# A change to a kernel

A Trainium2 kernel in raw Bass. Each change is traced through the code before it is run; then its result is given, and at the end why.

## The inputs

From the reference program:

~~~python
D_MODEL = 1024
BATCH = 1
SEQ = 1024
DEPTH = 2
DEC_BATCH = 8
DEC_SEQ = 4
PAST_LEN = 4096
PAGE_SIZE = 128
N_HEADS = 8
HEAD_DIM = 64
N_KV_HEADS = 2
GROUP = N_HEADS // N_KV_HEADS
ATTN_W = N_HEADS * HEAD_DIM
KV_W = N_KV_HEADS * HEAD_DIM
CONV_W = D_MODEL - ATTN_W
CONV_K = 3
WINDOW = 128
BLOCK = 128
W_BUF = min(WINDOW, PAST_LEN)
ROPE_THETA = 10000.0
PLE_DIM = 256
EPS = 1e-6
SCALE = HEAD_DIM ** -0.5
NEG = -1e30
IN_W = 2 * ATTN_W + 2 * KV_W + 4 * CONV_W
SPLITS = (ATTN_W, ATTN_W + KV_W, ATTN_W + 2 * KV_W, 2 * ATTN_W + 2 * KV_W,
          2 * ATTN_W + 2 * KV_W + CONV_W, 2 * ATTN_W + 2 * KV_W + 2 * CONV_W,
          2 * ATTN_W + 2 * KV_W + 3 * CONV_W)
kernel_name = "hymba_swa_sink_shortconv_ple_step"
_drawn_inputs = setup_inputs
def setup_inputs(seed: int = 0) -> dict:
    key = jax.random.key(seed)
    ks = jax.random.split(key, 18)
    f32 = jnp.float32
    n = lambda k, s, sc: jax.random.normal(k, s, f32) * sc
    return {
        "x_prompt": n(ks[0], (BATCH, SEQ, D_MODEL), 1.0),
        "x_sample": n(ks[1], (DEC_BATCH, DEC_SEQ, D_MODEL), 1.0),
        "cache_k": n(ks[2], (DEPTH, DEC_BATCH, W_BUF, N_KV_HEADS, HEAD_DIM), 1.0),
        "cache_v": n(ks[3], (DEPTH, DEC_BATCH, W_BUF, N_KV_HEADS, HEAD_DIM), 1.0),
        "state_conv": n(ks[4], (DEPTH, DEC_BATCH, CONV_K - 1, CONV_W), 1.0),
        "p_prompt": n(ks[5], (DEPTH, BATCH, SEQ, PLE_DIM), 1.0),
        "p_sample": n(ks[6], (DEPTH, DEC_BATCH, DEC_SEQ, PLE_DIM), 1.0),
        "g_norm": 1.0 + n(ks[7], (DEPTH, D_MODEL), 0.05),
        "w_in": n(ks[8], (DEPTH, D_MODEL, IN_W), D_MODEL ** -0.5),
        "sinks": n(ks[9], (DEPTH, N_HEADS), 0.5),
        "conv_w": n(ks[10], (DEPTH, CONV_K, CONV_W), CONV_K ** -0.5),
        "w_out": n(ks[11], (DEPTH, D_MODEL, D_MODEL), D_MODEL ** -0.5),
        "w_pg": n(ks[12], (DEPTH, D_MODEL, D_MODEL), D_MODEL ** -0.5),
        "w_pp": n(ks[13], (DEPTH, PLE_DIM, D_MODEL), PLE_DIM ** -0.5),
        "g_final": 1.0 + n(ks[14], (D_MODEL,), 0.05),
    }
def setup_inputs(seed=0):
    import zlib
    import numpy as np
    out = dict(_drawn_inputs(seed))
    spreads = {}
    factors = {'sinks': 8.0}
    for name, (base, spread) in spreads.items():
        noise = np.random.default_rng([zlib.crc32(name.encode()), seed]).standard_normal(out[name].shape)
        drawn = base * np.exp(spread * noise) if base else spread * noise
        out[name] = __import__('jax').numpy.asarray(drawn.astype(out[name].dtype))
    for name, factor in factors.items():
        out[name] = (out[name] * factor).astype(out[name].dtype)
    return out
~~~

## The kernel

This version passes the check below. Parts that the changes do not touch are left out, as marked.

~~~python
from contextlib import ExitStack
import concourse.bass as bass
from concourse import mybir
F32 = mybir.dt.float32
F32R = mybir.dt.float32r
U32 = mybir.dt.uint32
ALU = mybir.AluOpType
ACT = mybir.ActivationFunctionType
AX = mybir.AxisListType
P = 128
NEG = -1e30
EPS = 1e-6
def hybrid_trunk(nc, x_prompt, x_sample, cache_k, cache_v, state_conv, p_prompt, p_sample, g_norm, w_in,
                 sinks, conv_w, w_out, w_pg, w_pp, g_final, rope_cos, rope_sin, decode_mask,
                 y_prompt, y_sample, new_k_prompt, new_v_prompt, new_conv_prompt,
                 new_k_sample, new_v_sample, new_conv_sample):
    DEPTH, D = g_norm.shape
    SEQ = x_prompt.shape[1]
    DB, DS, _ = x_sample.shape
    NS = DB * DS
    T = SEQ + NS
    KT = D // P
    NCH = 3
    CH = T // NCH
    NB = SEQ // P
    PLE = p_prompt.shape[3]
    KP = PLE // P
    HD = cache_k.shape[4]
    H = sinks.shape[1]
    G = H // 2
    WB = cache_k.shape[2]
    CW = conv_w.shape[2]
    SCALE = float(HD) ** -0.5
    AW = H * HD
    LASTB = T - P
    assert T == NCH * CH and CH <= 512 and KT == 8 and HD == 64 and WB == P and G == 4 and CW == 4 * P
    C_Q, C_K, C_V = 0, AW, AW + P
    C_GA = AW + 2 * P
    C_BG, C_CG, C_HC, C_GC = (C_GA + AW + i * CW for i in range(4))
    A_TILES = [("k", 0, C_K)] + [("q", t, C_Q) for t in range(4)] + [("v", 0, C_V)]
# ... lines 41 to 43 left out
    NA = len(A_TILES)
    A_SLOTS, B_SLOTS = NCH * NA, NCH * KT
    GROUPS = A_SLOTS + B_SLOTS + 2 * B_SLOTS
    FT = NA + 2 * KT
    BCAST, KC_TURN, SC_TURN, QPACK, V_TURN = (3, 2), 7, 8, 17, 19
    D0, AT0 = 20, 26
    TAILS = 70
    NU = 2 * NB + 2
    P_LOADS, P_TURNS = (1, 4, 6), (2, 4, 6)
    def start_of(u):
        return AT0 + 12 * u // 5
    def at_slot(slot, **after):
        return [u for u in range(2 * NB) for d in after.values() if start_of(u) + d == slot]
    def decode_at(slot, d):
        return [g for g in range(2) if D0 + 3 * g + d == slot]
    def count(l, u):
        return l * NU + 2 + u
    def owned(l, c):
        return l * (2 * NB + 1) + 1 + 2 * min(NB, -(-(c + 1) * CH // P))
    def loads_of(w):
        f = w % FT
        if f < NA:
            return 2 if A_TILES[f][0] in ("q", "ga") else 1
        return 3 if f < NA + KT else 2
    def loaded_count(w):
        return 16 * sum(loads_of(i) for i in range(w % 2, w + 1, 2))
    def last_group(w):
        l, f = divmod(w, FT)
        if f < NA + KT:
            return l * GROUPS + NCH * f + NCH - 1
        return l * GROUPS + A_SLOTS + B_SLOTS + 2 * (NCH * (f - NA - KT) + NCH) - 1
    def uses(bank, g):
        return (g + 3 - bank) // 4
    def gates(l, kind, j, c):
        return l * B_SLOTS + (0 if kind == "gc" else 4 * NCH) + NCH * j + c + 1
    def exps(l, u):
        return l * (10 * NB + 4) + 4 + 5 * (u + 1)
    NSQ = B_SLOTS - NCH
    NTAIL = 5 + 2 * DS
    CONSTS = 16 * (1 + DEPTH * 4)
    with ExitStack() as ctx:
        at = [nc.sbuf_base + (-nc.sbuf_base) % 32]
        def place(name, shape, dtype, offset=None):
            n = 4
            for s in shape[1:]:
                n *= s
            if offset is None:
                offset = at[0]
                at[0] += n + (-n) % 32
            return nc.alloc_sbuf_tensor_at(name, shape, dtype, offset=offset), offset
        act, raw, rot, qps, vsa, kcT, vc, pw = [], [], [], [], [], [], [], []
        for i in range(2):
# ... lines 96 to 101 left out
            vsa.append(place(f"vsa{i}", [P, NB // 2, 2, 2, HD], F32R, lo + 4 * T)[0])
            kcT.append(place(f"kcT{i}", [P, DB, P], F32, lo + 4 * T + 4096)[0])
            vc.append(place(f"vc{i}", [P, DB, P], F32, lo + 4 * T + 8192)[0])
            pw.append(place(f"pw{i}", [P, 2, 8, P], F32R, lo + 4 * T + 4096)[0])
            if i == 0:
                xfin, _ = place("xfin", [P, KT, T], F32, off)
            else:
                xnat, _ = place("xnat", [P, NB + 1, D], F32, off)
        stage, _ = place("stage", [P, 2, KT + KP, P], F32)
        ws, _ = place("ws", [P, 2, 2, KT + KP, P], F32R)
        kT, off = place("kT", [P, T], F32)
        vsb, _ = place("vsb", [P, NB // 2, 2, 2, HD], F32R)
        vsmp, _ = place("vsmp", [P, P], F32)
        cosT, cos_at = place("cosT", [P, T], F32)
        sinT, _ = place("sinT", [P, T], F32)
        qst, _ = place("qst", [P, 2, G, P], F32R, cos_at)
        kst, _ = place("kst", [P, 2, 2, 2 * P], F32R, cos_at + 2 * G * P * 4)
        pT, _ = place("pT", [P, 2, KP, T], F32R, off)
        rb, _ = place("rb", [P, T], F32)
        up, off = place("up", [P, 2 + SEQ], F32)
        vraw, _ = place("vraw", [P, T], F32, off)
        us, _ = place("us", [P, DB, 2 + DS], F32)
        acc, _ = place("acc", [P, T], F32, off)
        yc, off = place("yc", [P, (NB + 1) * P], F32)
        diag, _ = place("diag", [P, NB + 1, P], F32, off)
        tmp, _ = place("tmp", [P, 2, CH], F32)
        gate, _ = place("gate", [P, 2, CH], F32)
        comb, _ = place("comb", [P, 4, P], F32)
        ptcp, _ = place("ptcp", [P, 2, 4 * P], F32)
        prev_mask, _ = place("prev_mask", [P, P], F32)
        vlast, _ = place("vlast", [P, P], F32)
        ident, _ = place("ident", [P, P], F32)
        ones, _ = place("ones", [P, P], F32)
        dmask, _ = place("dmask", [P, P + NS + G], F32)
        scT, _ = place("scT", [P, 4, 2 * DB], F32)
        utail, _ = place("utail", [P, 4, 2 + NS], F32)
        gT, _ = place("gT", [P, DEPTH + 1, KT], F32)
        cwT, _ = place("cwT", [P, DEPTH, 3, 4], F32)
        sink, _ = place("sink", [P, DEPTH, H], F32)
        sinkd, _ = place("sinkd", [P, DEPTH, 2], F32)
        nsink, _ = place("nsink", [P, DEPTH, H + 2], F32)
        st, _ = place("st", [P, 8, 4], F32)
        nr, _ = place("nr", [P, 7, NB + 1], F32)
        neg, _ = place("neg", [P, 1], F32)
# ... lines 146 to 149 left out
        def v_of(m, b, g):
            half = vsa[m] if b < NB // 2 else vsb
            return half[:, b % (NB // 2), g, :, :].rearrange("p h d -> p (h d)")
        ytmp = yc[:, 0:T].rearrange("p (c n) -> p c n", c=NCH)
        pn = ptcp[:].rearrange("p a n -> p (a n)").rearrange("p (b n) -> p b n", b=4)
        def psum(name, shape):
            return ctx.enter_context(nc.psum_tensor(name, shape, F32))
        ring = psum("ring", [P, 4, 512])
        aux = psum("aux", [P, 4, 512])
        pS = aux[:, 0:2, :].rearrange("p a n -> p (a n)")
        pT1 = aux[:, 2, :]
        pO = aux[:, 3, :]
        x_turns = [aux[:, 0:2, :], aux[:, 2:4, :], ring[:, 2:4, :]]
        y_turns = [pS] + [ring[:, i:i + 2, :].rearrange("p a n -> p (a n)") for i in (0, 2)]
        PARTS = ((0, 5), (5, NB + 1))
        REST = 2 * (NB + 1)
        Y_OF = ((0, 3, 5, 7), (1, 2, 4, 6, 8))
        def y_stored(b):
            e = 0 if b in Y_OF[0] else 1
            return y_ready[e], Y_OF[e].index(b) + 1
        pS4 = pS.rearrange("p (h n) -> p h n", h=4)
        names = """const_made g_in consts_in x_turned x_hi x_sq x_lo
            loaded0 loaded1 w_scaled w_hi w_lo w_used group_done free0 free1 free2 free3
# ... lines 173 to 179 left out
        S = {n: ctx.enter_context(nc.semaphore(n)) for n in names}
        const_made, consts_in = S["const_made"], S["consts_in"]
        loaded = [S["loaded0"], S["loaded1"]]
        free = [S[f"free{i}"] for i in range(4)]
        y_ready = [S["y_ready0"], S["y_ready1"]]
        x_in = [ctx.enter_context(nc.semaphore(f"x_in{b}")) for b in range(NB + 1)]
        group_done, w_hi, w_lo, w_used, w_scaled = (S[n] for n in ("group_done", "w_hi", "w_lo", "w_used", "w_scaled"))
        def cols(c):
            return slice(c * CH, (c + 1) * CH)
        def xblock(b):
            return (b * P, P) if b < NB else (SEQ, NS)
        block = ctx.enter_context(nc.Block())
        @block.sync
        def _(sp):
            for l in range(DEPTH):
                for f in range(FT):
                    w = l * FT + f
                    s = w % 2
                    if w == 1:
                        for b in range(0, NB, 2):
                            sp.dma_start(xnat[:, b, :], x_prompt[0, b * P:(b + 1) * P, :]).then_inc(x_in[b], 16)
                        sp.dma_start(xnat[P - NS:P, NB, :], x_sample.rearrange("b s d -> (b s) d")).then_inc(x_in[NB], 16)
                    if w >= 2:
                        sp.wait_ge(w_lo, w - 1)
# ... lines 204 to 238 left out
                    if f == (1 if l else 2):
                        if l == 0:
                            sp.wait_ge(S["x_turned"], NB + 1)
                        else:
                            sp.wait_ge(group_done, l * GROUPS)
                            sp.wait_ge(S["tail_out"], 16 * NTAIL * l)
                        mx = 1 - l % 2
# ... lines 246 to 265 left out
                        else:
                            sp.dma_start(pn[0:NS, 0, :], p_sample[l].rearrange("b s n -> (b s) n"))\
                              .then_inc(S["p_in"], 16)
            for b in range(NB + 1):
                sp.wait_ge(*y_stored(b))
                if b < NB:
                    sp.dma_start(y_prompt[0, b * P:(b + 1) * P, :], xnat[:, b, :]).then_inc(S["y_out"], 16)
                else:
                    sp.dma_start(y_sample.rearrange("b s d -> (b s) d"), xnat[P - NS:P, b, :]).then_inc(S["y_out"], 16)
            sp.wait_ge(S["y_out"], 16 * (NB + 1))
            sp.wait_ge(S["cache_out"], 16 * 2 * DEPTH)
            sp.wait_ge(S["tail_out"], 16 * NTAIL * DEPTH)
        @block.gpsimd
        def _(pool):
            pool.memset(ident[:], 0.0).then_inc(S["pool_step"], 1)
            pool.memset(prev_mask[:], 1.0).then_inc(S["pool_step"], 1)
            pool.wait_ge(S["pool_step"], 2)
            pool.affine_select(out=ident[:], in_=ident[:], compare_op=ALU.not_equal, fill=1.0, base=0,
                               pattern=[[-1, P]], channel_multiplier=1).then_inc(const_made, 1)
            pool.affine_select(out=prev_mask[:], in_=prev_mask[:], compare_op=ALU.is_gt, fill=0.0, base=0,
                               pattern=[[1, P]], channel_multiplier=-1).then_inc(const_made, 1)
            pool.memset(ones[:], 1.0).then_inc(const_made, 1)
            pool.memset(neg[:], NEG).then_inc(const_made, 1)
            pool.memset(nr[:, 6, NB:NB + 1], 1.0).then_inc(const_made, 1)
            pool.wait_ge(S["g_in"], 16)
            def mask(l, u):
                n = l * (2 * NB - 2) + u - 2
                halves = pw[1 - l % 2]
                pool.wait_ge(S["pl_done"], l * 2 * NB + u + 1)
                pool.affine_select(out=halves[:, 0], in_=halves[:, 1], compare_op=ALU.is_ge, fill=0.0, base=0,
                                   pattern=[[0, 8], [1, P]], channel_multiplier=-1).then_inc(S["masked"], 1)
                pool.wait_ge(S["masked"], 2 * n + 1)
                pool.affine_select(out=halves[:, 1], in_=halves[:, 1], compare_op=ALU.is_gt, fill=0.0, base=0,
                                   pattern=[[0, 8], [-1, P]], channel_multiplier=1).then_inc(S["masked"], 1)
            def masks(l, f, parts):
                for part in parts:
                    for u in at_slot(NCH * (f - 2) + part, split=5):
                        if u >= 2:
                            mask(l, u)
            for l in range(DEPTH):
                for f in range(FT):
                    w = l * FT + f
                    s, n = w % 2, KT if f < NA + KT else KT + KP
                    pool.wait_ge(loaded[s], loaded_count(w))
                    if f < NA:
                        for k in range(0, n, 2):
                            part = stage[:, s, k:k + 2, :]
                            scaled = nc.gpsimd.tensor_tensor(part, part, gT[:, l, k:k + 2].rearrange("p (k a) -> p k a", a=1)
                                                             .to_broadcast([P, 2, P]), ALU.mult)
                        scaled.then_inc(w_scaled, 1)
                    masks(l, f, (1, 2, 3))
                    pool.wait_ge(w_hi, w + 1)
                    for k in range(0, n, 2):
                        rest = nc.gpsimd.tensor_tensor(ws[:, s, 1, k:k + 2, :], stage[:, s, k:k + 2, :],
                                                       ws[:, s, 0, k:k + 2, :].bitcast(F32), ALU.subtract)
                    rest.then_inc(w_lo, 1)
        @block.tensor
        def _(pe):
            def group(g, w, x, tiles, cs, waits=None, last=None):
                out = ring[:, g % 4, 0:CH]
                if g >= 4:
                    pe.wait_ge(free[g % 4], g // 4)
                n = len(tiles)
                for i, (kw, kx) in enumerate(tiles):
                    if waits:
                        pe.wait_ge(*waits(i))
                    for wp, xp in ((0, 0), (0, 1), (1, 0)):
                        mm = nc.tensor.matmul(out, ws[:, w % 2, wp, kw, :], x[:, xp, kx, cs],
                                              start=(i == 0 and wp == 0 and xp == 0), stop=(i == n - 1 and wp == 1))
                mm.then_inc(group_done, 1)
            def scores(l, u):
                b, g = u // 2, u % 2
                n = l * 2 * NB + u + 1
                pe.wait_ge(S["scores_taken"], count(l, u))
                pe.wait_ge(S["qk_hi"], 3 * n)
                pe.wait_ge(S["qk_lo"], 3 * n)
                keys = slice(0, P if b == 0 else 2 * P)
                for t in range(G):
                    for part in range(2):
                        mm = nc.tensor.matmul(pS4[:, t, keys], qst[:, g, t, :], kst[:, g, part, keys],
                                              start=(part == 0), stop=(part == 1))
                mm.then_inc(S["scores_done"], 1)
            def turn(l, u):
                pe.wait_ge(S["probs_ready"], count(l, u) + 1)
                pe.wait_ge(S["pl_done"], l * 2 * NB + u)
                for t in range(4):
                    mm = nc.tensor.transpose(pT1[:, t * P:(t + 1) * P], combs[u % 2][:, t, :], ident[:])
                mm.then_inc(S["p_turned"], 1)
# ... lines 354 to 367 left out
            def decode_cache(l, g):
                rows = slice(g * HD, (g + 1) * HD)
                mx = 1 - l % 2
                pe.wait_ge(S["q_packed"], l + 1)
                pe.wait_ge(S["kc_taken"], l + 1)
                pe.wait_ge(S["v_taken"], 2 * (l + 1))
                pe.wait_ge(S["v_lo"], 2 * (l + 1))
                pe.wait_ge(S["scores_taken"], l * NU + g)
                for i in range(DB):
                    mm = nc.tensor.matmul(pS[:, i * G * DS:(i + 1) * G * DS], kcT[mx][rows, i, :],
                                          qps[mx][rows, i, :, :].rearrange("p a b -> p (a b)"), start=True, stop=True)
                mm.then_inc(S["dcache_done"], 1)
            def decode_scores(l, g):
                rows = slice(g * HD, (g + 1) * HD)
                pe.wait_ge(S["dcache_taken"], 2 * l + g + 1)
                nc.tensor.transpose(pS[:, 512:512 + P], skt, ident[:])
                mm = nc.tensor.matmul(pS[:, 512 + P:512 + P + NS], qps[1 - l % 2][rows].rearrange("p a b c -> p (a b c)"),
                                      kT[rows, SEQ:T], start=True, stop=True)
                mm.then_inc(S["scores_done"], 1)
            def decode_turn(l, g):
                pe.wait_ge(S["probs_ready"], l * NU + g + 1)
                pe.wait_ge(S["pt_taken"], 4 * l + 2 * g)
                pe.wait_ge(S["pl_done"], l * 2 * NB)
                flat = comb[:].rearrange("p a n -> p (a n)")
                nc.tensor.transpose(pT1[:, 0:P], flat[:, 0:P], ident[:])
                mm = nc.tensor.transpose(pT1[0:NS, P:2 * P], flat[:, P:P + NS], ident[:])
                mm.then_inc(S["p_turned"], 1)
# ... lines 395 to 401 left out
                                 skip_group_check=True)
                for i in range(DB):
                    r = slice(i * G * DS, (i + 1) * G * DS)
                    mm = nc.tensor.matmul(pO[rows, r], vc[1 - l % 2][:, i, rows], ptcp[:, 0, r], start=False,
                                          stop=(i == DB - 1), skip_group_check=True)
                mm.then_inc(S["pv_done"], 1)
            def norm_sums(acc_ready, more=False):
                pe.wait_ge(S["acc_done"], acc_ready)
                for b in range(NB + 1):
                    t0 = b * P if b < NB else LASTB
                    mm = nc.tensor.matmul(pT1[:, b:b + 1], acc[:, t0:t0 + P], ones[:, 0:1], start=True, stop=True)
                if not more:
                    mm.then_inc(S["ss_done"], 1)
            def last_sums(part):
                pe.wait_ge(S["sq_out"], DEPTH * B_SLOTS - 1 + part)
                for b in range(*PARTS[part]):
                    t0 = b * P if b < NB else LASTB
                    mm = nc.tensor.matmul(pT1[:, REST + b:REST + b + 1], yc[:, t0:t0 + P], ones[:, 0:1], start=True,
                                          stop=True)
                mm.then_inc(S["ss_done"], 1)
            def broadcast(l):
                pe.wait_ge(S["diag_done"], l + 1)
                for b in range(NB):
                    mm = nc.tensor.matmul(pS[:, b * P:(b + 1) * P], ones[:], diag[:, b, :], start=True, stop=True)
                    if b == 3:
                        mm.then_inc(S["bcast_done"], 1)
                mm = nc.tensor.matmul(pO[:, 0:P], ones[:], diag[:, NB, :], start=True, stop=True)
                mm.then_inc(S["bcast_done"], 1)
            def turn_x(b):
                n = xblock(b)[1]
                pe.wait_ge(x_in[b], 16)
                if b >= 3:
                    pe.wait_ge(S["x_lo"], b - 2)
                for k in range(KT):
                    mm = nc.tensor.transpose(x_turns[b % 3][:, k // 4, (k % 4) * P:(k % 4) * P + n],
                                             xnat[P - n:P, b, k * P:(k + 1) * P], ident[P - n:P, P - n:P])
                mm.then_inc(S["x_turned"], 1)
            pe.wait_ge(const_made, 5)
            for l in range(DEPTH):
# ... lines 441 to 443 left out
                for f in range(NA):
                    w = l * FT + f
                    for c in range(NCH):
# ... lines 447 to 451 left out
                        pe.wait_ge(w_lo, w + 1)
                        waits = None
                        if l and f == 0:
                            waits = lambda i, c=c: (S["out_split"], (l - 1) * B_SLOTS + NCH * i + c + 1)
                        group(g0 + s, w, xa, [(k, k) for k in range(KT)], cols(c), waits)
                        if s == 0 and l:
# ... lines 458 to 504 left out
                for f in range(KT):
                    w = l * FT + NA + f
                    pe.wait_ge(w_lo, w + 1)
                    for c in range(NCH):
                        waits = None
                        if f == 0:
                            waits = lambda i, c=c: (S["mix_split"], l * B_SLOTS + NCH * i + c + 1)
                        group(g0 + NCH * f + c, w, mx, [(k, k) for k in (4, 5, 6, 7, 0, 1, 2, 3)], cols(c), waits)
                        if c == 0 and f in P_TURNS:
# ... lines 514 to 527 left out
                for f in range(KT):
                    w = l * FT + NA + KT + f
                    pe.wait_ge(w_lo, w + 1)
                    for c in range(NCH):
                        s = NCH * f + c
                        if s == 0:
                            pe.wait_ge(S["p_hi"], 3 * (l + 1))
                            pe.wait_ge(S["p_lo"], 3 * (l + 1))
                        if l == DEPTH - 1 and s == B_SLOTS - 1:
                            norm_sums(l * NSQ + B_SLOTS - 2 * NCH, more=True)
                        group(g0 + 2 * s, w, pT, [(KT + k, k) for k in range(KP)], cols(c))
                        waits = None
                        if f == 0:
                            waits = lambda i, c=c: (S["mid_split"], l * B_SLOTS + NCH * i + c + 1)
                        group(g0 + 2 * s + 1, w, xa, [(k, k) for k in range(KT)], cols(c), waits)
            def turn_y(b):
                t0 = b * P if b < NB else LASTB
                pe.wait_ge(S["y_scaled"], B_SLOTS - (b < PARTS[1][0]))
                if b < 3:
                    for i in () if b == 0 else (2 * b - 2, 2 * b - 1):
                        pe.wait_ge(free[i], uses(i, DEPTH * GROUPS))
                else:
                    pe.wait_ge(*y_stored(b - 3))
                for k in range(KT):
                    mm = nc.tensor.transpose(y_turns[b % 3][:, k * P:(k + 1) * P], xfin[:, k, t0:t0 + P], ident[:])
                mm.then_inc(S["y_turned"], 1)
            last_sums(0)
            for b in range(3):
                turn_y(b)
            last_sums(1)
            for b in range(3, NB + 1):
                turn_y(b)
        @block.scalar
        def _(sc):
            def split_weights(w):
                f = w % FT
                n = KT if f < NA + KT else KT + KP
                if f < NA:
                    sc.wait_ge(w_scaled, (w // FT) * NA + f + 1)
                else:
                    sc.wait_ge(loaded[w % 2], loaded_count(w))
                if w >= 2:
                    sc.wait_ge(group_done, last_group(w - 2) + 1)
                    sc.wait_ge(w_lo, w - 1)
                nc.scalar.activation(ws[:, w % 2, 0, 0:n, :], stage[:, w % 2, 0:n, :], ACT.Copy).then_inc(w_hi, 1)
            def bank(g):
                sc.wait_ge(group_done, g + 1)
                return ring[:, g % 4, 0:CH]
            def high(dst, s, ready):
                sc.wait_ge(*ready)
                nc.scalar.activation(dst, tmp[:, s % 2, :], ACT.Copy).then_inc(S["hi_out"], 1)
            with nc.allow_non_contiguous_dma("a few small vectors, one value to a partition"):
                sc.dma_start(gT[:, 0:DEPTH, :], g_norm.rearrange("l (k p) -> p l k", p=P)).then_inc(S["g_in"], 16)
                for b in range(1, NB, 2):
                    sc.dma_start(xnat[:, b, :], x_prompt[0, b * P:(b + 1) * P, :]).then_inc(x_in[b], 16)
            def square_x(b):
                r0 = P - xblock(b)[1]
                if b == NB:
                    sc.wait_ge(const_made, 5)
                if b:
                    sc.wait_ge(S["x_sq"], b)
                nc.scalar.activation(diag[r0:P, 0:KT, :].rearrange("p a n -> p (a n)"), xnat[r0:P, b, :], ACT.Square,
                                     accum_out=nr[r0:P, 6, b:b + 1]).then_inc(S["x_sq"], 1)
            for b in range(NB + 1):
                t0, n = xblock(b)
                sc.wait_ge(S["x_turned"], b + 1)
                src = x_turns[b % 3].rearrange("p a (k n) -> p (a k) n", n=P)[:, :, 0:n]
                nc.scalar.activation(act[0][:, 0, :, t0:t0 + n], src, ACT.Copy).then_inc(S["x_hi"], 1)
                if b == 0:
                    split_weights(0)
                for i in {3: (0,), 4: (1, 2), 5: (3,), 6: (4,), 7: (5,), NB: range(6, NB + 1)}.get(b, ()):
                    square_x(i)
                if b == 6:
                    split_weights(1)
            def y_root(part):
                bs = slice(*PARTS[part])
                sc.wait_ge(S["mean_done"], DEPTH + 1 + part)
                nc.scalar.activation(nr[:, 1, bs], nr[:, 0, bs], ACT.Sqrt).then_inc(S["root_done"], 1)
            def y_evict(b):
                sc.wait_ge(S["y_turned"], b + 1)
                sc.wait_ge(S["r_done"], 1 + (b >= PARTS[1][0]))
                nc.scalar.activation(xnat[:, b, :], y_turns[b % 3], ACT.Copy, scale=nr[:, 5, b:b + 1])\
                  .then_inc(y_ready[1], 1)
            sums = 0
            for l in range(DEPTH):
                xa, mx = act[l % 2], act[1 - l % 2]
                m = 1 - l % 2
                g0 = l * GROUPS
                for s in range(A_SLOTS):
# ... lines 617 to 623 left out
                    for u in at_slot(s, exps=1):
                        sc.wait_ge(S["negm_done"], 2 * (count(l, u) + 1))
                        cb = combs[u % 2]
                        for t in range(4):
                            nc.scalar.activation(cb[:, t, :], cb[:, t, :], ACT.Exp, bias=st[:, 1, t:t + 1],
                                                 scale=SCALE, accum_out=st[:, 4, t:t + 1]).then_inc(S["exp_done"], 1)
                        nc.scalar.activation(st[:, 3, :], st[:, 2, :], ACT.Exp).then_inc(S["exp_done"], 1)
                    for u in at_slot(s, split=-3):
# ... lines 632 to 638 left out
                        key = slice(b % 2 * P, (b % 2 + 1) * P)
                        nc.scalar.activation(qst[own, gg, :, :], raw[m][own, :, tok], ACT.Copy).then_inc(S["qk_hi"], 1)
                        nc.scalar.activation(kst[own, gg, 0, key], kT[own, tok], ACT.Copy).then_inc(S["qk_hi"], 1)
                        nc.scalar.activation(kst[other, gg, 0, key], kT[own, tok], ACT.Copy).then_inc(S["qk_hi"], 1)
                    if s and A_TILES[(s - 1) // NCH][0] == "ga":
                        sums += 1
                        high(mx[:, 0, A_TILES[(s - 1) // NCH][1], cols((s - 1) % NCH)], s, (S["sum_ready"], sums))
                    if s == 0:
                        sc.wait_ge(S["mean_done"], l + 1)
                        nc.scalar.activation(nr[:, 1, :], nr[:, 0, :], ACT.Sqrt).then_inc(S["root_done"], 1)
                    if s == BCAST[min(l, 1)]:
                        sc.wait_ge(S["bcast_done"], 2 * l + 1)
# ... lines 651 to 719 left out
                    if s == TAILS:
                        sc.wait_ge(S["tail_turned"], l + 1)
                        ctail = comb[:].rearrange("p a n -> p (a n)")[0:2 + NS, :]
                        nc.scalar.activation(ctail, pS[0:2 + NS, 0:512], ACT.Copy).then_inc(S["tail_taken"], 1)
                        nc.scalar.activation(ptcp[:, 0, 0:P], pS[:, 512:512 + P], ACT.Copy).then_inc(S["tail_taken"], 1)
                        nc.scalar.activation(ptcp[0:NS, 0, P:2 * P], pS[0:NS, 640:640 + P], ACT.Copy)\
                          .then_inc(S["tail_taken"], 1)
# ... lines 727 to 742 left out
                for s in range(B_SLOTS):
# ... lines 744 to 748 left out
                    if c == 0 and f in P_TURNS:
# ... lines 750 to 754 left out
                        nc.scalar.activation(pT[:, 0, :, t0:t0 + n], pS.rearrange("p (k n) -> p k n", k=KP)[:, :, 0:n],
                                             ACT.Copy).then_inc(S["p_hi"], 1)
                g0 += B_SLOTS
                for s in range(B_SLOTS):
                    f, c = s // NCH, s % NCH
                    w = l * FT + NA + KT + f
                    if c == 0 and w + 1 < DEPTH * FT:
                        split_weights(w + 1)
                    g = g0 + 2 * s + 1
                    src = bank(g)
                    if s >= 2:
                        sc.wait_ge(free[(g - 5) % 4], uses((g - 5) % 4, g - 4))
                    nc.scalar.activation(gate[:, s % 2, :], src, ACT.Sigmoid).then_inc(free[g % 4], 1)
                    if l == DEPTH - 1 and s == B_SLOTS - 1:
                        y_root(0)
                    if l < DEPTH - 1:
                        sums += 1
                        high(mx[:, 0, f, cols(c)], s, (S["sum_ready"], sums))
                        last = tmp[:, s % 2, :]
                    else:
                        sc.wait_ge(S["out_split"], l * B_SLOTS + s + 1)
                        last = xfin[:, f, cols(c)]
                    if s >= 2 * NCH:
                        sc.wait_ge(S["acc_done"], l * NSQ + s - 2 * NCH + 1)
                    nc.scalar.activation(acc[:, cols(c)] if f == 0 else ytmp[:, c, :], last, ACT.Square)\
                      .then_inc(S["sq_out"], 1)
                    if l == DEPTH - 1:
                        if s == 0:
                            sc.wait_ge(S["gf_in"], 16)
                        nc.scalar.activation(last, last, ACT.Copy, scale=gT[:, DEPTH, f:f + 1]).then_inc(S["y_scaled"], 1)
            for b in (1, 2):
                y_evict(b)
            y_root(1)
            for b in (4, 6, 8):
                y_evict(b)
        @block.vector
        def _(ve):
            V = nc.vector
            steps = [0]
            def link(ins):
                steps[0] += 1
                ins.then_inc(S["dve_step"], 1)
                ve.wait_ge(S["dve_step"], steps[0])
            def mean(n, sums, bs=slice(0, NB + 1)):
                V.tensor_scalar(nr[:, 0, bs], sums, 1.0 / D, EPS, ALU.mult, ALU.add).then_inc(S["mean_done"], 1)
            def norm_scale(n, bs=slice(0, NB + 1)):
                ve.wait_ge(S["root_done"], n + 1)
                link(V.reciprocal(nr[:, 2, bs], nr[:, 1, bs]))
                link(V.tensor_tensor(nr[:, 3, bs], nr[:, 2, bs], nr[:, 2, bs], ALU.mult))
                link(V.scalar_tensor_tensor(nr[:, 4, bs], nr[:, 3, bs], -0.5, nr[:, 0, bs], ALU.mult, ALU.mult))
                last = V.scalar_tensor_tensor(nr[:, 5, bs], nr[:, 4, bs], 1.5, nr[:, 2, bs], ALU.add, ALU.mult)
                if n < DEPTH:
                    link(last)
                else:
                    last.then_inc(S["r_done"], 1)
                    ve.wait_ge(S["r_done"], n - DEPTH + 1)
            def bank(g):
                ve.wait_ge(group_done, g + 1)
                return ring[:, g % 4, 0:CH]
            highs = [0]
            def low(x, t, c, s, done):
                dst, hi = x[:, 1, t, cols(c)], x[:, 0, t, cols(c)]
                highs[0] += 1
                ve.wait_ge(S["hi_out"], highs[0])
                V.tensor_tensor(dst, tmp[:, s % 2, :], hi.bitcast(F32), ALU.subtract).then_inc(done, 1)
# ... lines 820 to 826 left out
            def add_squares(l, s):
                f, c = s // NCH, s % NCH
                if l == DEPTH - 1 and f == KT - 1:
                    return
                ve.wait_ge(S["sq_out"], l * B_SLOTS + s + 1)
                if f == 0:
                    return
                if f >= 2:
                    ve.wait_ge(S["acc_done"], l * NSQ + s - 2 * NCH + 1)
                V.tensor_tensor(acc[:, cols(c)], acc[:, cols(c)], ytmp[:, c, :], ALU.add).then_inc(S["acc_done"], 1)
            for l in range(DEPTH):
                xa, mx = act[l % 2], act[1 - l % 2]
                m = 1 - l % 2
                g0 = l * GROUPS
                if l:
                    ve.wait_ge(S["ss_done"], l)
                    mean(l, pT1[:, 0:NB + 1])
                else:
# ... lines 845 to 876 left out
                def divide(l, u):
                    ve.wait_ge(S["exp_done"], exps(l, u))
                    link(V.tensor_tensor(st[:, 5, :], st[:, 4, :], st[:, 3, :], ALU.add))
                    ve.wait_ge(S["probs_ready"], count(l, u))
                    V.reciprocal(st[:, 6, :], st[:, 5, :]).then_inc(S["inverse_ready"], 1)
                def decode_divide(l, g):
                    flat = comb[:].rearrange("p a n -> p (a n)")[:, 0:P + NS]
                    ve.wait_ge(S["exp_done"], exps(l, -1) - 2 + 2 * g)
                    link(V.tensor_tensor(st[:, 5, 0:1], st[:, 4, 0:1], st[:, 3, 0:1], ALU.add))
                    link(V.reciprocal(st[:, 6, 0:1], st[:, 5, 0:1]))
                    V.tensor_scalar(flat, flat, st[:, 6, 0:1], None, ALU.mult).then_inc(S["probs_ready"], 1)
                def scores_of(l, u):
                    b, gg = u // 2, u % 2
                    U = count(l, u)
# ... lines 891 to 902 left out
                def decode_scores_of(l, gg):
                    U = l * NU + gg
                    flat = comb[:].rearrange("p a n -> p (a n)")[:, 0:P + NS]
                    ve.wait_ge(S["scores_done"], U + 1)
                    V.tensor_tensor(flat, pS[:, 512:512 + P + NS], dmask[:, 0:P + NS], ALU.add).then_inc(S["scores_taken"], 1)
                    ve.wait_ge(S["scores_taken"], U + 1)
                    link(V.tensor_reduce(st[:, 0, 0:1], flat, AX.X, ALU.max))
                    V.scalar_tensor_tensor(st[:, 1, 0:1], st[:, 0, 0:1], -SCALE, nsink[:, l, H + gg:H + gg + 1],
                                           ALU.mult, ALU.min).then_inc(S["negm_done"], 1)
                    ve.wait_ge(S["negm_done"], 2 * U + 1)
                    V.tensor_tensor(st[:, 2, 0:1], st[:, 1, 0:1], sinkd[:, l, gg:gg + 1], ALU.add)\
                     .then_inc(S["negm_done"], 1)
                def split_low(l, u):
                    b, gg = u // 2, u % 2
                    own, other = slice(gg * HD, (gg + 1) * HD), slice((1 - gg) * HD, (2 - gg) * HD)
                    tok = slice(b * P, (b + 1) * P)
                    key = slice(b % 2 * P, (b % 2 + 1) * P)
                    ve.wait_ge(S["qk_hi"], 3 * (l * 2 * NB + u) + 2)
                    V.tensor_tensor(qst[other, gg, :, :], raw[m][own, :, tok], qst[own, gg, :, :].bitcast(F32),
                                    ALU.subtract).then_inc(S["qk_lo"], 1)
                    for half in (own, other):
                        V.tensor_tensor(kst[half, gg, 1, key], kT[own, tok],
                                        kst[own, gg, 0, key].bitcast(F32), ALU.subtract).then_inc(S["qk_lo"], 1)
                def probs_low(l, u):
                    which = 0 if u < 2 else 1
                    flat = "p a n -> p (a n)"
                    ve.wait_ge(S["ph_done"], l * 2 * NB + u + 1)
                    V.tensor_tensor(pw[m][:, which, 4:8, :].rearrange(flat), pT1,
                                    pw[m][:, which, 0:4, :].bitcast(F32).rearrange(flat), ALU.subtract)\
                     .then_inc(S["pl_done"], 1)
                def take_o(l, u):
                    b, gg = u // 2, u % 2
                    own = slice(gg * HD, (gg + 1) * HD)
                    ve.wait_ge(S["o_shifted"], l * 2 * NB + u + 1)
                    V.tensor_tensor(raw[m][own, :, b * P:(b + 1) * P], pO[own, :].rearrange("p (t n) -> p t n", t=4),
                                    ot[own, :].rearrange("p (t n) -> p t n", t=4), ALU.add).then_inc(S["o_taken"], 1)
# ... lines 939 to 1030 left out
                behind(A_SLOTS + 1)
                ve.wait_ge(S["mix_split"], (l + 1) * B_SLOTS)
                g0 += A_SLOTS
                for s in range(B_SLOTS):
# ... lines 1035 to 1038 left out
                    t = tmp[:, s % 2, :]
                    V.tensor_tensor(t, bank(g), xa[:, 0, f, cols(c)].bitcast(F32), ALU.add).then_inc(free[g % 4], 1)
                    ve.wait_ge(free[g % 4], uses(g % 4, g + 1))
                    V.tensor_tensor(t, t, xa[:, 1, f, cols(c)].bitcast(F32), ALU.add).then_inc(S["sum_ready"], 1)
                    if c == 0 and f in P_TURNS:
                        i = P_TURNS.index(f)
                        ve.wait_ge(S["p_hi"], 3 * l + i + 1)
                        t0, n = (i * 512, 512) if i < 2 else (SEQ, NS)
                        V.tensor_tensor(pT[:, 1, :, t0:t0 + n], pS.rearrange("p (k n) -> p k n", k=KP)[:, :, 0:n],
                                        pT[:, 0, :, t0:t0 + n].bitcast(F32), ALU.subtract).then_inc(S["p_lo"], 1)
                low(xa, KT - 1, NCH - 1, B_SLOTS - 1, S["mid_split"])
                g0 += B_SLOTS
                for s in range(B_SLOTS):
# ... lines 1052 to 1055 left out
                        add_squares(l, s - 1)
                    g = g0 + 2 * s
                    t = tmp[:, s % 2, :]
                    x = xfin[:, f, cols(c)]
                    if l == DEPTH - 1:
                        link(V.tensor_tensor(x, xa[:, 0, f, cols(c)].bitcast(F32), xa[:, 1, f, cols(c)].bitcast(F32), ALU.add))
                    src = bank(g)
                    ve.wait_ge(free[(g + 1) % 4], uses((g + 1) % 4, g + 2))
                    V.tensor_tensor(t, src, gate[:, s % 2, :], ALU.mult).then_inc(free[g % 4], 1)
                    ve.wait_ge(free[g % 4], uses(g % 4, g + 1))
                    if l < DEPTH - 1:
                        link(V.tensor_tensor(t, t, xa[:, 0, f, cols(c)].bitcast(F32), ALU.add))
                        V.tensor_tensor(t, t, xa[:, 1, f, cols(c)].bitcast(F32), ALU.add).then_inc(S["sum_ready"], 1)
                    else:
                        V.tensor_tensor(x, x, t, ALU.add).then_inc(S["out_split"], 1)
                if l < DEPTH - 1:
                    low(mx, KT - 1, NCH - 1, B_SLOTS - 1, S["out_split"])
                add_squares(l, B_SLOTS - 1)
            def scale_y(b):
                ve.wait_ge(S["y_turned"], b + 1)
                V.tensor_scalar(xnat[:, b, :], y_turns[b % 3], nr[:, 5, b:b + 1], None, ALU.mult).then_inc(y_ready[0], 1)
            def y_norm(part):
                bs = slice(*PARTS[part])
                ve.wait_ge(S["ss_done"], DEPTH + part)
                link(V.tensor_scalar(nr[:, 4, bs], pT1[:, bs], 1.0 / D, EPS, ALU.mult, ALU.add))
                V.scalar_tensor_tensor(nr[:, 0, bs], pT1[:, REST + bs.start:REST + bs.stop], 1.0 / D, nr[:, 4, bs],
                                       ALU.mult, ALU.add).then_inc(S["mean_done"], 1)
                norm_scale(DEPTH + part, bs)
            y_norm(0)
            scale_y(0)
            y_norm(1)
            for b in (3, 5, 7):
                scale_y(b)
_INS = ["x_prompt", "x_sample", "cache_k", "cache_v", "state_conv", "p_prompt", "p_sample", "g_norm", "w_in",
        "sinks", "conv_w", "w_out", "w_pg", "w_pp", "g_final"]
def _constants(seq, batch, steps, past, head_dim, group, window):
    import numpy as np
    inv = (10000.0 ** (-np.arange(0, head_dim, 2) / head_dim)).astype(np.float32)
    pos = np.concatenate([np.arange(seq), np.tile(past + np.arange(steps), batch)]).astype(np.float32)
# ... lines 1095 to 1102 left out
    return (np.tile(cos, (4, 1)), np.concatenate([-sin, sin] * 2, 0),
            np.concatenate([mask, flags], 1).astype(np.float32))
def kernel(**inputs):
# ... lines 1106 to 1111 left out
    def give(name, a):
        arrays[f"in_{name}_dram"] = a
        args.append(nc.dram_tensor(f"in_{name}_dram", a.shape, _mybir.dt.from_np(a.dtype), kind="ExternalInput").ap())
# ... lines 1115 to 1126 left out
    for i, s in enumerate(outs):
        args.append(nc.dram_tensor(f"out_{i}_dram", s, f32, kind="ExternalOutput").ap())
# ... lines 1129 to 1132 left out
~~~

## The check

Each version is built for the chip and then run in the instruction-level simulator with its race detector on. The run must end, and the outputs must be finite and agree with the reference within bounds. A version can fail by a data race, a semaphore race, a deadlock, NaN or inf, wrong values, a read of memory that it has not written, or a refusal by the build. The simulator fills memory that was never written with NaN and refuses most reads of bytes that still belong to an earlier tile. The race detector takes semaphore waits and drains, with what follows from them, as order. Queue order serves between TensorE's matmuls and transposes, except in the row-tile case below; on another engine it does not order a compute instruction's write after an earlier compute instruction's read, whatever the distance. It also counts as data races, when nothing orders them, two engines on one PSUM bank and 32-partition quadrant, reads included; two matmuls from different row tiles of one tiling mode into one bank and quadrant; and two Pool instructions in which different Q7 cores both read or both write the same 16 partitions, the cores being counted from each operand's start partition. A wait on an engine's compute instruction covers its earlier compute instructions. Most reads of SBUF or PSUM bytes last written under another tensor's name are refused, padding included.

## Change 1, to the kernel above

~~~diff
--- before.py
+++ after.py
@@ -105,6 +105,7 @@
             pw.append(place(f"pw{i}", [P, 2, 8, P], F32R, lo + 4 * T + 4096)[0])
             if i == 0:
                 xfin, _ = place("xfin", [P, KT, T], F32, off)
+                ynat, _ = place("ynat", [P, 2, D], F32, lo)
             else:
                 xnat, _ = place("xnat", [P, NB + 1, D], F32, off)
         stage, _ = place("stage", [P, 2, KT + KP, P], F32)
@@ -161,9 +162,15 @@
         pO = aux[:, 3, :]
         x_turns = [aux[:, 0:2, :], aux[:, 2:4, :], ring[:, 2:4, :]]
         y_turns = [pS] + [ring[:, i:i + 2, :].rearrange("p a n -> p (a n)") for i in (0, 2)]
-        PARTS = ((0, 5), (5, NB + 1))
+        y_turns.append(aux[:, 2:4, :].rearrange("p a n -> p (a n)"))
+        PARTS = ((0, 2), (2, 5), (5, NB + 1))
         REST = 2 * (NB + 1)
-        Y_OF = ((0, 3, 5, 7), (1, 2, 4, 6, 8))
+        Y_OF = ((0, 2, 5, 7), (1, 3, 4, 6, 8))
+        Y_AT = (0, 3, 0, 1, 2, 0, 1, 2, 0)
+        def y_part(b):
+            return [p for p, (a, z) in enumerate(PARTS) if a <= b < z][0]
+        def y_of(b):
+            return ynat[:, b, :] if b < 2 else xnat[:, b, :]
         def y_stored(b):
             e = 0 if b in Y_OF[0] else 1
             return y_ready[e], Y_OF[e].index(b) + 1
@@ -269,7 +276,7 @@
             for b in range(NB + 1):
                 sp.wait_ge(*y_stored(b))
                 if b < NB:
-                    sp.dma_start(y_prompt[0, b * P:(b + 1) * P, :], xnat[:, b, :]).then_inc(S["y_out"], 16)
+                    sp.dma_start(y_prompt[0, b * P:(b + 1) * P, :], y_of(b)).then_inc(S["y_out"], 16)
                 else:
                     sp.dma_start(y_sample.rearrange("b s d -> (b s) d"), xnat[P - NS:P, b, :]).then_inc(S["y_out"], 16)
             sp.wait_ge(S["y_out"], 16 * (NB + 1))
@@ -405,20 +412,33 @@
                     mm = nc.tensor.matmul(pO[rows, r], vc[1 - l % 2][:, i, rows], ptcp[:, 0, r], start=False,
                                           stop=(i == DB - 1), skip_group_check=True)
                 mm.then_inc(S["pv_done"], 1)
-            def norm_sums(acc_ready, more=False):
+            def norm_sums(acc_ready, part=None):
                 pe.wait_ge(S["acc_done"], acc_ready)
-                for b in range(NB + 1):
+                for b in range(NB + 1) if part is None else range(*PARTS[part]):
                     t0 = b * P if b < NB else LASTB
                     mm = nc.tensor.matmul(pT1[:, b:b + 1], acc[:, t0:t0 + P], ones[:, 0:1], start=True, stop=True)
-                if not more:
+                if part is None:
                     mm.then_inc(S["ss_done"], 1)
             def last_sums(part):
-                pe.wait_ge(S["sq_out"], DEPTH * B_SLOTS - 1 + part)
+                norm_sums((DEPTH - 1) * NSQ + (KT - 2) * NCH, part)
+                pe.wait_ge(S["sq_out"], DEPTH * B_SLOTS - 2 + part)
                 for b in range(*PARTS[part]):
                     t0 = b * P if b < NB else LASTB
                     mm = nc.tensor.matmul(pT1[:, REST + b:REST + b + 1], yc[:, t0:t0 + P], ones[:, 0:1], start=True,
                                           stop=True)
                 mm.then_inc(S["ss_done"], 1)
+            def turn_y(b):
+                t0 = b * P if b < NB else LASTB
+                pe.wait_ge(S["y_scaled"], B_SLOTS - 2 + y_part(b))
+                last = [i for i in range(b) if Y_AT[i] == Y_AT[b]]
+                if last:
+                    pe.wait_ge(*y_stored(last[-1]))
+                elif Y_AT[b] in (1, 2):
+                    for i in (2 * Y_AT[b] - 2, 2 * Y_AT[b] - 1):
+                        pe.wait_ge(free[i], uses(i, DEPTH * GROUPS))
+                for k in range(KT):
+                    mm = nc.tensor.transpose(y_turns[Y_AT[b]][:, k * P:(k + 1) * P], xfin[:, k, t0:t0 + P], ident[:])
+                mm.then_inc(S["y_turned"], 1)
             def broadcast(l):
                 pe.wait_ge(S["diag_done"], l + 1)
                 for b in range(NB):
@@ -533,29 +553,23 @@
                         if s == 0:
                             pe.wait_ge(S["p_hi"], 3 * (l + 1))
                             pe.wait_ge(S["p_lo"], 3 * (l + 1))
-                        if l == DEPTH - 1 and s == B_SLOTS - 1:
-                            norm_sums(l * NSQ + B_SLOTS - 2 * NCH, more=True)
                         group(g0 + 2 * s, w, pT, [(KT + k, k) for k in range(KP)], cols(c))
                         waits = None
                         if f == 0:
                             waits = lambda i, c=c: (S["mid_split"], l * B_SLOTS + NCH * i + c + 1)
                         group(g0 + 2 * s + 1, w, xa, [(k, k) for k in range(KT)], cols(c), waits)
-            def turn_y(b):
-                t0 = b * P if b < NB else LASTB
-                pe.wait_ge(S["y_scaled"], B_SLOTS - (b < PARTS[1][0]))
-                if b < 3:
-                    for i in () if b == 0 else (2 * b - 2, 2 * b - 1):
-                        pe.wait_ge(free[i], uses(i, DEPTH * GROUPS))
-                else:
-                    pe.wait_ge(*y_stored(b - 3))
-                for k in range(KT):
-                    mm = nc.tensor.transpose(y_turns[b % 3][:, k * P:(k + 1) * P], xfin[:, k, t0:t0 + P], ident[:])
-                mm.then_inc(S["y_turned"], 1)
-            last_sums(0)
-            for b in range(3):
-                turn_y(b)
+                        if l == DEPTH - 1 and s == B_SLOTS - 2:
+                            last_sums(0)
+                            turn_y(0)
+                            pe.wait_ge(S["mean_done"], DEPTH + 1)
+                            turn_y(1)
+            pe.wait_ge(*y_stored(1))
             last_sums(1)
-            for b in range(3, NB + 1):
+            turn_y(2)
+            turn_y(3)
+            turn_y(4)
+            last_sums(2)
+            for b in range(5, NB + 1):
                 turn_y(b)
         @block.scalar
         def _(sc):
@@ -605,8 +619,8 @@
                 nc.scalar.activation(nr[:, 1, bs], nr[:, 0, bs], ACT.Sqrt).then_inc(S["root_done"], 1)
             def y_evict(b):
                 sc.wait_ge(S["y_turned"], b + 1)
-                sc.wait_ge(S["r_done"], 1 + (b >= PARTS[1][0]))
-                nc.scalar.activation(xnat[:, b, :], y_turns[b % 3], ACT.Copy, scale=nr[:, 5, b:b + 1])\
+                sc.wait_ge(S["r_done"], 1 + y_part(b))
+                nc.scalar.activation(y_of(b), y_turns[Y_AT[b]], ACT.Copy, scale=nr[:, 5, b:b + 1])\
                   .then_inc(y_ready[1], 1)
             sums = 0
             for l in range(DEPTH):
@@ -761,12 +775,15 @@
                     if c == 0 and w + 1 < DEPTH * FT:
                         split_weights(w + 1)
                     g = g0 + 2 * s + 1
+                    if l == DEPTH - 1 and s == B_SLOTS - 1:
+                        y_root(0)
+                        y_evict(1)
                     src = bank(g)
                     if s >= 2:
                         sc.wait_ge(free[(g - 5) % 4], uses((g - 5) % 4, g - 4))
                     nc.scalar.activation(gate[:, s % 2, :], src, ACT.Sigmoid).then_inc(free[g % 4], 1)
                     if l == DEPTH - 1 and s == B_SLOTS - 1:
-                        y_root(0)
+                        y_root(1)
                     if l < DEPTH - 1:
                         sums += 1
                         high(mx[:, 0, f, cols(c)], s, (S["sum_ready"], sums))
@@ -782,9 +799,8 @@
                         if s == 0:
                             sc.wait_ge(S["gf_in"], 16)
                         nc.scalar.activation(last, last, ACT.Copy, scale=gT[:, DEPTH, f:f + 1]).then_inc(S["y_scaled"], 1)
-            for b in (1, 2):
-                y_evict(b)
-            y_root(1)
+            y_evict(3)
+            y_root(2)
             for b in (4, 6, 8):
                 y_evict(b)
         @block.vector
@@ -834,6 +850,16 @@
                 if f >= 2:
                     ve.wait_ge(S["acc_done"], l * NSQ + s - 2 * NCH + 1)
                 V.tensor_tensor(acc[:, cols(c)], acc[:, cols(c)], ytmp[:, c, :], ALU.add).then_inc(S["acc_done"], 1)
+            def scale_y(b):
+                ve.wait_ge(S["y_turned"], b + 1)
+                V.tensor_scalar(y_of(b), y_turns[Y_AT[b]], nr[:, 5, b:b + 1], None, ALU.mult).then_inc(y_ready[0], 1)
+            def y_norm(part):
+                bs = slice(*PARTS[part])
+                ve.wait_ge(S["ss_done"], DEPTH + part)
+                link(V.tensor_scalar(nr[:, 4, bs], pT1[:, bs], 1.0 / D, EPS, ALU.mult, ALU.add))
+                V.scalar_tensor_tensor(nr[:, 0, bs], pT1[:, REST + bs.start:REST + bs.stop], 1.0 / D, nr[:, 4, bs],
+                                       ALU.mult, ALU.add).then_inc(S["mean_done"], 1)
+                norm_scale(DEPTH + part, bs)
             for l in range(DEPTH):
                 xa, mx = act[l % 2], act[1 - l % 2]
                 m = 1 - l % 2
@@ -1059,6 +1085,9 @@
                     x = xfin[:, f, cols(c)]
                     if l == DEPTH - 1:
                         link(V.tensor_tensor(x, xa[:, 0, f, cols(c)].bitcast(F32), xa[:, 1, f, cols(c)].bitcast(F32), ALU.add))
+                    if l == DEPTH - 1 and s == B_SLOTS - 1:
+                        y_norm(0)
+                        scale_y(0)
                     src = bank(g)
                     ve.wait_ge(free[(g + 1) % 4], uses((g + 1) % 4, g + 2))
                     V.tensor_tensor(t, src, gate[:, s % 2, :], ALU.mult).then_inc(free[g % 4], 1)
@@ -1071,20 +1100,10 @@
                 if l < DEPTH - 1:
                     low(mx, KT - 1, NCH - 1, B_SLOTS - 1, S["out_split"])
                 add_squares(l, B_SLOTS - 1)
-            def scale_y(b):
-                ve.wait_ge(S["y_turned"], b + 1)
-                V.tensor_scalar(xnat[:, b, :], y_turns[b % 3], nr[:, 5, b:b + 1], None, ALU.mult).then_inc(y_ready[0], 1)
-            def y_norm(part):
-                bs = slice(*PARTS[part])
-                ve.wait_ge(S["ss_done"], DEPTH + part)
-                link(V.tensor_scalar(nr[:, 4, bs], pT1[:, bs], 1.0 / D, EPS, ALU.mult, ALU.add))
-                V.scalar_tensor_tensor(nr[:, 0, bs], pT1[:, REST + bs.start:REST + bs.stop], 1.0 / D, nr[:, 4, bs],
-                                       ALU.mult, ALU.add).then_inc(S["mean_done"], 1)
-                norm_scale(DEPTH + part, bs)
-            y_norm(0)
-            scale_y(0)
             y_norm(1)
-            for b in (3, 5, 7):
+            scale_y(2)
+            y_norm(2)
+            for b in (5, 7):
                 scale_y(b)
 _INS = ["x_prompt", "x_sample", "cache_k", "cache_v", "state_conv", "p_prompt", "p_sample", "g_norm", "w_in",
         "sinks", "conv_w", "w_out", "w_pg", "w_pp", "g_final"]
~~~

### Trace

**Step 1. The hunks.** Constants: T=1056, CH=352, NB=8, KT=8, B_SLOTS=24, NA=22 (since FT=NA+16 and GROUPS=3·NA+72; the value is set in omitted lines), NSQ=21, REST=18.
- a. New SBUF alias `ynat` [P,2,D] at `lo` of i=0, 8 KiB.
- b. `y_turns[3]` = aux banks 2:4 (`pT1`, `pO`). PARTS has three parts, with new `Y_OF`, `Y_AT`, `y_part`, `y_of`.
- c. The SP stores of blocks 0 and 1 read `ynat`.
- d. `norm_sums` takes a part and is called from `last_sums`. The `sq_out` wait becomes 46+part. `turn_y` is rewritten.
- e. PE: `last_sums(0)`, `turn_y(0)`, a `mean_done` wait and `turn_y(1)` move into the loop at s=22. The tail order is new.
- f. ScalarE `y_evict`: `r_done` ≥ 1+part, new targets.
- g. ScalarE at s=23: `y_root(0)` and `y_evict(1)` before the sigmoid, `y_root(1)` after it.
- h. ScalarE tail: evict 3, root 2, evict 4, 6, 8.
- i–k. VectorE: `y_norm(0)` and `scale_y(0)` at s=23. The tail is `y_norm(1)`, `scale_y(2)`, `y_norm(2)`, scale 5 and 7.

NA itself depends on lines 41 to 43, so the steps below use only relative group numbers: g0 is the start of the last phase and DEPTH·GROUPS = g0+48.

**Step 2. `last_sums(0)` at s=22: can its waits be met?** It needs `acc_done` ≥ 21+18 = 39. Layer 1 adds for s=3..20 only (f=0 and f=7 return), giving 18 increments. The last comes from `add_squares(1,20)` in VectorE trip 21, which needs `sq_out` ≥ 45.

`sq_out` ≥ 46 is the Square of s=21 (f=7, c=0), which needs `out_split` ≥ 46 from VectorE trip 21. Those need groups g0+42 and g0+43, which PE issued earlier. Both waits are met.

Tokens 0..255 of `yc` lie in c=0 (0..351). Part 1 reads 256..639, inside c≤1 (up to 703), under `sq_out` ≥ 47. Part 2 waits for 48. The coverage is right.

**Step 3. The chain PE, VectorE, ScalarE at s=23: a cycle?**
- `ss_done` becomes 2 after `last_sums(0)`, and `y_norm(0)` waits for DEPTH+0 = 2.
- VectorE reaches trip 23 after trip 22, which needs g0+44 and the sigmoid of g0+45. Both groups precede the inserted PE block.
- The omitted head of trip 23 calls `add_squares(1,22)`, which waits for `sq_out` ≥ 47, ScalarE's s=22 Square. That needs `out_split` 47 from trip 22.
- `mean_done` reaches 3. `y_root(0)` runs at the top of ScalarE s=23 and gives `root_done` 3. `norm_scale(2)` gives `r_done` 1.
- `turn_y(0)` needs `y_scaled` ≥ 22 (s=21), and `turn_y(1)` follows `mean_done` ≥ 3.
- `scale_y(0)` needs `y_turned` 1. `y_evict(1)` needs `y_turned` 2 and `r_done` 1.
- PE's groups g0+46 and g0+47 wait on `free` for g0+42 and g0+43, already released.

No instruction here waits on something issued after it.

**Step 4. Part 0 in PSUM.** `turn_y(0)` writes aux 0:2, last read by the `p_hi`/`p_lo` instructions, which PE waited for at s=0. `turn_y(1)` overwrites aux 2:4. VectorE's two reads of `pT1` end with the instruction that increments `mean_done`, and `pe.wait_ge(S["mean_done"], DEPTH + 1)` covers it.

`scale_y(0)` reads banks 0–1 while `y_evict(1)` reads banks 2–3, so the banks are disjoint. `pe.wait_ge(*y_stored(1))` (`y_ready1` ≥ 1) then precedes `last_sums(1)`'s writes into bank 2. That write-after-read is closed.

**Step 5. `ynat`.** `lo` is defined in lines 96 to 101, which are left out. The printed aliases at `lo + 4*T` with index m = 1−l%2 place `lo` of i=0 in the buffer shared with `act[0]`, which is mx in layer 1. Its last printed PE readers are the w_out groups, long finished by group g0+45.

Each `ynat` row block is fully written under its own name by `scale_y(0)` and `y_evict(1)` before SP reads it under `y_stored`. Whether `lo` overlaps live `xfin` bytes depends on the omitted lines, so this is not decided here. The alias takes an explicit offset and uses no new space.

**Step 6. `xnat` against `act[1]` (xa in layer 1).** The first write to `xnat` is now `scale_y(2)`, after VectorE's loop. Its s=23 reads of xa were closed by `link`, and `bank(g0+46)` was waited on. `y_turned` ≥ 3 comes from a PE instruction after group g0+47, so PE's reads of xa are finished. `y_evict(3)` follows `r_done` 2, which is after those VectorE reads. Safe.

**Step 7. `nr` rows.** `y_root(1)` sits after the s=23 sigmoid and waits for `mean_done` ≥ 4, which comes from `y_norm(1)` after VectorE's loop. VectorE trip 23 needs `free` from that sigmoid, which was issued before `y_root(1)`, so it can finish the multiply and reach `out_split` 48.

After the loop stands `add_squares(l, B_SLOTS - 1)`. For l=1, s=23, f=7, the line `if l == DEPTH - 1 and f == KT - 1: return` comes before the `sq_out` wait. It therefore does not wait for ScalarE's Square of s=23, which is behind `y_root(1)`. The same early return applies to `add_squares(1,22)`, which corrects step 3: that call has no wait at all.

`y_norm(1)` needs `ss_done` 3 from `last_sums(1)`, which needs `sq_out` 47 and `y_ready1` 1. Both are available, so there is no cycle. The parts use disjoint columns of `nr`.

**Step 8. The tail turns.**
- `turn_y(2)`: `y_scaled` ≥ 23, `y_stored(0)`, aux 0:2.
- `turn_y(3)` and `turn_y(4)`: ring banks 0–1 and 2–3 after `free[i]` reaches its final count.
- Blocks 5, 6, 7, 8 wait for `y_stored` of 2, 3, 4, 5, and need `y_scaled` 24.
- The increment order is 0, 2, 5, 7 on `y_ready0` and 1, 3, 4, 6, 8 on `y_ready1`, matching `Y_OF`.

**Step 9. `last_sums(2)` against `y_norm(1)`: is bank 2 guarded?** `y_norm(1)` reads `pT1[:, 2:5]` and `pT1[:, 20:23]`. `last_sums(2)` writes `pT1[:, 5:9]` and `pT1[:, 23:27]`. This is the same bank (aux 2) and all quadrants. The Trainium skill, page "PSUM — Partial Sum Buffer", states that a TensorE write and a VectorE read on one bank and quadrant collide even at disjoint columns.

PE's waits between `last_sums(1)` and the first write of `last_sums(2)` are:
- `y_scaled` ≥ 23 (ScalarE s=22).
- `y_ready0` ≥ 1 (`scale_y(0)`).
- The final `free[0..3]`. VectorE's increments come from trips 22 and 23, before `y_norm(1)`. ScalarE's come from the sigmoids, before `y_root(1)`.
- `acc_done` ≥ 39, met long before.

The wait `sq_out` ≥ 48 would imply `mean_done` ≥ 4, because the Square of s=23 follows `y_root(1)`. But it stands after `norm_sums(..., part)`, the first line of `last_sums`. The four matmuls `nc.tensor.matmul(pT1[:, b:b + 1], acc[:, t0:t0 + P], ...)` for b=5..8 are issued before it.

In the passing version all `acc` sums were done once, ahead of any read, and the later write waited on a `sq_out` count behind `y_root(0)`. Here nothing orders these four writes after VectorE's reads of bank 2.

**Step 10. Weighing.** No deadlock was found in steps 2, 3 and 7. The counts and token coverage agree, and the operands are of kinds the engines permit (fp32 PSUM reads, SBUF outputs). `ynat`'s placement is undecided and at most a possible fault. The missing order in step 9 is structural: no semaphore chain links `y_norm(1)`'s PSUM reads to the `norm_sums` matmuls of part 2 on any schedule. The forecast is a data race, reported as a PSUM bank conflict on aux bank 2 between TensorE and VectorE.

Verdict before the run: it fails with a data race (chance of passing: 7 in 100).

### Result

The version failed with a data race.

~~~text
PsumBankConflict: PSUM bank conflict (core 0): PE WRITE(aux) and the earlier DVE READ(aux) both use PSUM bank 6, partitions 0-31, and nothing orders them: the earlier instruction is DVE instruction #1244 and engine PE is only synchronized with DVE instructions through #1242.
Prior Instruction I-14060 : DVE TensorScalarPtr wait:S[ss_done]>=3 out=[dt.float32@nr_102_set+38:[[63, 128], [1, 3]]] in=[dt.float32@aux_set+1026:[[2048, 128], [1, 3]], 0.0009765625, 0.000001] op0=AluOpType.mult reverse0=False op1=AluOpType.add reverse1=False apply_transpose=False is_tensor_scalar_addr=False is_scalar_tensor_tensor=False is_tensor_tensor_scan=False negate_second_output=False  update:S[dve_step]++1
Current Instruction I-9465 :  PE Matmult wait:S[acc_done]>=39 out=[dt.float32@aux_set+1029:[[2048, 128], [1, 1]]] in=[dt.float32@ones_92_set:[[128, 128], [1, 1]], dt.float32@acc_82_set+640:[[1056, 128], [1, 128]]] start_tensor_calc=True stop_tensor_calc=True tile_size=(128, 128) tile_position=(0, 0) 
~~~

## Trying a fix

Step 9 found this fault. PSUM bank 6 is aux bank 2: the read at aux+1026, width 3, is `y_norm(1)` on `pT1[:, 2:5]`; the write at aux+1029 from acc+640 is block 5 of `norm_sums` in `last_sums(2)`, issued before the `sq_out` wait of 48.

~~~diff
--- before.py
+++ after.py
@@ -421,6 +421,6 @@
                     mm.then_inc(S["ss_done"], 1)
             def last_sums(part):
+                pe.wait_ge(S["sq_out"], DEPTH * B_SLOTS - 2 + part)
                 norm_sums((DEPTH - 1) * NSQ + (KT - 2) * NCH, part)
-                pe.wait_ge(S["sq_out"], DEPTH * B_SLOTS - 2 + part)
                 for b in range(*PARTS[part]):
                     t0 = b * P if b < NB else LASTB
~~~

For part 2, `sq_out` 48 comes from the Square behind `y_root(1)`, which waited for `mean_done` 4, so both reads of `y_norm(1)` precede every write of `last_sums(2)`. Parts 0 and 1 keep their existing waits in another order. No count or space changes, and that Square needs only `last_sums(1)`, so no cycle arises. The remaining risk is a later fault that the abort hid, such as one around `ynat`, whose offset `lo` is set in left-out lines. Chance of passing: 88 in 100.

The patched version passed the check.

The run confirms the swap as a cure under the check; the patched version was not run on a chip. The four `acc` sums of part 2 now await the s=23 Square. A wait for `mean_done` ≥ 4 before `last_sums(2)` would also do.

"needs only `last_sums(1)`" is false: that Square also waits for `out_split` ≥ 48 and `acc_done`. VectorE raises both before `y_norm(1)`, from groups that PE issued before `last_sums(1)`, so there is still no cycle.

## Why change 1 failed

The deciding rule is in the Trainium skill, "PSUM — Partial Sum Buffer": two engines on one bank and quadrant collide even at disjoint columns. Before the change, all `acc` sums preceded `y_norm(0)`, and the second part's writes waited on `sq_out` ≥ 48, behind `y_root(0)`. By that page, a chip would raise `PSUM_COLLISION` and could corrupt the reads if the accesses overlap in time (not run).

The trace in hindsight. Step 9 decided it.

Step 1 is false: "NA=22". `B_SLOTS` = 24 and `GROUPS = A_SLOTS + B_SLOTS + 2 * B_SLOTS` do not fix NA; it is the length of `A_TILES`, completed in left-out lines, so 22 was a guess. The printed `if s == TAILS` with `TAILS = 70` needs `A_SLOTS` above 70, while 3·22 is 66. No later step used it.

Step 3 is false in "`add_squares(1,22)`, which waits for `sq_out` ≥ 47": f=7 returns before any wait, as step 7 corrected.

Steps 2 and 3 assumed the left-out trip head, and step 5 rested on the left-out `lo`. The patched version keeps `ynat` unchanged and passes, which clears that doubt in the simulator only.

To carry over. When one PSUM bank holds partial results that are produced and read in several parts, check that some wait, direct or through a chain of waits, orders the other engine's last read of the previous part before the first matmul of the next part in the same quadrants, even where the columns are disjoint. Code inserted ahead of an existing wait is not covered by that wait.
